# A change to a kernel

A Trainium2 kernel in Tile. Each change is traced through the code before it is run; then its result is given, and at the end why.

## The inputs

From the reference program:

~~~python
D_MODEL = 1024
BATCH = 1
SEQ = 256
DEPTH = 1
GRID_W = 64
CTX_LEN = 256
ATTN_WIDTH = 512
N_HEADS = 8
N_KV_HEADS = 2
HEAD_DIM = ATTN_WIDTH // N_HEADS
KV_REP = N_HEADS // N_KV_HEADS
KV_WIDTH = N_KV_HEADS * HEAD_DIM
CONV_WIDTH = D_MODEL - ATTN_WIDTH
CONV_HEADS = 8
CONV_K = 3
MIX_WIDTH = ATTN_WIDTH + CONV_WIDTH
IN_COLS = ATTN_WIDTH + 2 * KV_WIDTH + 3 * CONV_WIDTH
ROPE_THETA = 10000.0
ROPE_AXIS_DIM = HEAD_DIM // 2
ROPE_FREQS = ROPE_AXIS_DIM // 2
Q_BLOCK = 128
N_GROUPS = 4
EXPERTS_PER_GROUP = 8
N_EXPERTS = N_GROUPS * EXPERTS_PER_GROUP
TOP_K = 2
D_EXPERT = 768
MOE_BLOCK = 128
N_MOD = 6
EPS = 1e-6
CHUNK = 64
D_FF = 2816
FFN_RES_WEIGHT = 0.5
ADA_SUBLAYERS = 3
ADA_WIDTH = ADA_SUBLAYERS * 3 * D_MODEL
MLA_HEADS = 8
MLA_Q_RANK = 256
MLA_KV_RANK = 128
MLA_NOPE = 64
MLA_ROPE = 32
MLA_V = 64
CA_HEADS = 8
CA_HEAD_DIM = 64
CA_LEFT_CHUNKS = 8
CA_BAND = CA_LEFT_CHUNKS + 1
MAX_REL_DIST = 256
CA_WIDTH = CA_HEADS * CA_HEAD_DIM
NEG_INF = -1e30
def setup_inputs(seed=0):
    out = dict(first_inputs(seed))
    for name, value in second_inputs(seed + 1).items():
        if name != "x":
            out[name + "_2"] = value
    return out
def setup_inputs(seed=0):
    import zlib
    import numpy as np
    out = dict(_drawn_inputs(seed))
    spreads = {}
    factors = {'norm1_g': 4.949,
     'q_norm_g': 8.0,
     'k_norm_g': 8.0,
     'attn_out_g': 6.32,
     'conv_out_g': 8.0,
     'norm2_g': 4.715,
     'final_g': 2.836,
     'mla_q_norm_2': 8.0,
     'mla_kv_norm_2': 2.829,
     'rel_bias_2': 4.384,
     'ffn2_norm_2': 3.848}
    for name, (base, spread) in spreads.items():
        noise = np.random.default_rng([zlib.crc32(name.encode()), seed]).standard_normal(out[name].shape)
        drawn = base * np.exp(spread * noise) if base else spread * noise
        out[name] = __import__('jax').numpy.asarray(drawn.astype(out[name].dtype))
    for name, factor in factors.items():
        out[name] = (out[name] * factor).astype(out[name].dtype)
    return out
~~~

## The kernel

This version passes the check below. Parts that the changes do not touch are left out, as marked.

~~~python
import math
from contextlib import ExitStack
import numpy as np
import concourse.bass as bass
import concourse.tile as tile
from concourse import mybir
from concourse.bass import ds
from concourse._compat import with_exitstack
F32 = mybir.dt.float32
F32R = mybir.dt.float32r
I32 = mybir.dt.int32
AF = mybir.ActivationFunctionType
OP = mybir.AluOpType
AX = mybir.AxisListType
PSUM = bass.MemoryType.PSUM
DRAM = bass.MemoryType.DRAM
P = 128
D = 1024
KD = D // P
T = 256
# ... lines 21 to 59 left out
    I = inputs
# ... lines 61 to 89 left out
def tile_kernel(ctx: ExitStack, tc: tile.TileContext, A: dict, out: bass.AP):
    nc = tc.nc
    SB = dict(reuse_waits="tile")
    psum = {}
    def cut(**tags):
# ... lines 95 to 99 left out
        psum["pool"] = psum["stack"].enter_context(
            tc.tile_pool(name="psum_" + "_".join(tags), bufs=1, space=PSUM, **SB))
# ... lines 102 to 106 left out
    def mm_bank(name="mm"):
# ... lines 108 to 111 left out
    def split(hi, lo, src, eng=None):
        nc.scalar.copy(hi, src)
        (eng or nc.vector).tensor_tensor(lo, src, hi.bitcast(F32), op=OP.subtract)
# ... lines 115 to 118 left out
    keep = ctx.enter_context(tc.tile_pool(name="keep", bufs=1))
    small = ctx.enter_context(tc.tile_pool(name="small", bufs=2))
# ... lines 121 to 134 left out
    ones = keep.tile([P, P], F32, name="ones")
    nc.gpsimd.memset(ones, 1.0)
# ... lines 137 to 139 left out
    X = keep.tile([P, 2, D], F32, name="X")
# ... lines 141 to 146 left out
    def wide(shape, tag, name=None):
        return wides["pool"].tile(shape, F32, tag=tag, bufs=dict(tmp=2, dg=4, full=2, sq=4)[tag], name=name or tag)
    def load_part(pool, W, part):
        raws = []
        for q in range(2):
# ... lines 152 to 154 left out
            raws.append(raw)
        return raws
# ... lines 157 to 160 left out
    def gemv_steps(raws, sT, bias=None, R=None):
        ps = mm_bank("gv")
        if R is None:
            R = wide([P, 512], "tmp", "R")
        if bias is not None:
            r, row = bias
            for j in range(4):
                nc.tensor.matmul(ps[32 * j:32 * j + 32, :256], ones[r:r + 1, 0:32], row[:, 256 * j:256 * j + 256],
                                 start=True, stop=False, tile_position=(r, 32 * j))
        for k in range(KD):
            for j in range(4):
                nc.tensor.matmul(ps[32 * j:32 * j + 32, :256], sT[:, k, :],
                                 raws[k // 4][:, k % 4, 256 * j:256 * j + 256],
                                 start=(bias is None and k == 0), stop=(k == KD - 1), tile_position=(0, 32 * j))
# ... lines 175 to 177 left out
    def all_sums(acc):
        ps = mm_bank("gv")
        R = wide([P, 512], "tmp", "R")
        for j in range(4):
            nc.tensor.matmul(ps[32 * j:32 * j + 32, :256], ones[:, 0:32], acc[:, 256 * j:256 * j + 256],
                             start=True, stop=True, tile_position=(0, 32 * j))
# ... lines 184 to 192 left out
    def gemv_mod(R, dst, b, g=None, col=0):
        nc.vector.tensor_tensor(jh(dst), gemv_cols(R)[:, :, col:col + 97:32], jh(b), op=OP.add)
        if g is not None:
            nc.vector.scalar_tensor_tensor(dst, dst, 1.0, g, op0=OP.add, op1=OP.mult)
    def gemv_modp(R, dst, b, g=None):
        R, m = R[:, 0:256], R[:, 256:512]
        qk = lambda a: a.rearrange("p (q k) -> p q k", k=KD)
        nc.vector.tensor_tensor(qk(m), qk(R), ka("dsel")[:, :, None].to_broadcast([P, 32, KD]), op=OP.mult)
        nc.vector.tensor_reduce(dst, m.rearrange("p (q k) -> p k q", k=KD), axis=AX.X, op=OP.add)
        nc.vector.tensor_tensor(dst, dst, b, op=OP.add)
        if g is not None:
# ... lines 204 to 207 left out
    def row_sums_steps(raws, s, acc, brow=None):
        nc.scalar.activation(acc, raws[0][:, 0], AF.Copy, scale=s[:, 0:1])
        if brow is not None:
            r, row = brow
            nc.vector.tensor_tensor(acc[r:r + 1], acc[r:r + 1], row, op=OP.add)
        for k in range(1, KD):
            nc.vector.scalar_tensor_tensor(acc, raws[k // 4][:, k % 4], s[:, k:k + 1], acc, op0=OP.mult, op1=OP.add)
# ... lines 215 to 220 left out
    def sum_bcast_steps(acc):
        for n in range(2):
            ns = slice(512 * n, 512 * n + 512)
            ps = mm_bank("bc")
            nc.tensor.matmul(ps, ones, acc[:, ns], start=True, stop=True)
            nc.scalar.copy(acc[:, ns], ps)
            yield n
    def keep_warm(n, src, bank=acc_bank):
        ps = bank("warm")
        for i in range(n):
            nc.tensor.matmul(ps[:, 0:src.shape[-1]], ident, src, start=True, stop=True)
    dry = small.tile([P, 1], F32, name="dry", bufs=1)
    junk = small.tile([P, 512], mybir.dt.bfloat16, name="junk", bufs=1)
    def sumsq(dst, src):
        nc.scalar.activation(junk[:, 0:src.shape[-1]], src, AF.Square, accum_out=dst)
    def diag(r):
        dg = wide([P, P], "dg")
        nc.vector.tensor_scalar(dg, ident, r, None, op0=OP.mult)
        return dg
    def row_rstd(x, r=None):
        s2 = small.tile([P, 2], F32, tag="s2", bufs=4, name="s2")
        if r is None:
            r = small.tile([P, 1], F32, tag="rs", bufs=4, name="rs")
        sumsq(s2[:, 0:1], x[:, 0:512])
        nc.vector.tensor_scalar(s2[:, 0:1], s2[:, 0:1], 1.0 / D, EPS, op0=OP.mult, op1=OP.add)
        sumsq(s2[:, 1:2], x[:, 512:1024])
        nc.scalar.activation(r, s2[:, 1:2], AF.Sqrt, bias=s2[:, 0:1], scale=1.0 / D)
        nc.vector.reciprocal(r, r)
        return r
    def scale_split(hi, lo, src, sc, sh, pool_lo=False):
        full = wide([P, T], "full")
        nc.scalar.activation(hi, src, AF.Identity, bias=sh, scale=sc)
        nc.vector.tensor_scalar(full, src, sc, sh, op0=OP.mult, op1=OP.add)
        (nc.gpsimd if pool_lo else nc.vector).tensor_tensor(lo, full, hi.bitcast(F32), op=OP.subtract)
    def norm_banks(*tags):
        return [bank(tag, "xT") for tag in tags]
    def norm_T(banks, x, t, n, s2=None):
        if s2 is not None:
            sumsq(s2[:, t, n:n + 1], x[:, t, 512 * n:512 * n + 512])
        for k in range(4 * n, 4 * n + 4):
            o = (k % 2) * T + t * P
            nc.tensor.transpose(banks[k // 2][:, o:o + P], x[:, t, k * P:(k + 1) * P], ident)
    def rstd(r, s2, t):
        nc.vector.tensor_scalar(s2[:, t, 0:1], s2[:, t, 0:1], 1.0 / D, EPS, op0=OP.mult, op1=OP.add)
# ... lines 265 to 271 stand in the diff
        fulls = []
        for k in range(KD + 1):
            if k < KD:
                full = wide([P, T], "full")
                o = (k % 2) * T
                nc.vector.scalar_tensor_tensor(full, banks[k // 2][:, o:o + T], scol[:, k:k + 1], rbs,
                                               op0=OP.mult, op1=OP.mult)
                nc.scalar.activation(hi[:, k], full, AF.Identity, bias=bcol[:, k:k + 1])
                fulls.append(full)
            if k:
                j = k - 1
                nc.vector.scalar_tensor_tensor(lo[:, j], fulls[j], bcol[:, j:j + 1], hi[:, j].bitcast(F32),
                                               op0=OP.add, op1=OP.subtract)
    g_keep = ctx.enter_context(tc.tile_pool(name="g_keep", bufs=1, **SB))
    GT2 = g_keep.tile([P, D], F32, name="GT2")
    GS2 = g_keep.tile([P, D], F32, name="GS2")
    SH2 = g_keep.tile([P, D], F32, name="SH2")
    G1 = g_keep.tile([P, D], F32, name="G1")
    R5 = GT2[:, 768:1024]
    gs2p = g_keep.tile([P, KD], F32, name="gs2p")
    sh2p = g_keep.tile([P, KD], F32, name="sh2p")
    rs = g_keep.tile([P, 2], F32, name="rs")
    open_wide()
    st_ak = ExitStack()
    ak = st_ak.enter_context(tc.tile_pool(name="ak", bufs=1, **SB))
    wgr = ak.tile([P, KD, 36], F32, name="wgr")
    Lc = ak.tile([P, 36], F32, name="Lc")
    def ka(name):
        o, n = _COLS[name]
        return KA[:, o - N_KEEP:o - N_KEEP + n]
    GT1 = G1
    R4 = GS2[:, 0:512]
# ... lines 304 to 308 left out
    KA = ak.tile([P, CONST.shape[1] - N_KEEP], F32, name="KA")
# ... lines 310 to 313 left out
    vtok = GT2[:, T:T + 512].rearrange("p (a d) -> p a d", a=4)
    rinv = GT2[:, 0:T]
# ... lines 316 to 321 left out
    nc.sync.dma_start(X, A["x"][0].rearrange("(t p) d -> p t d", p=P))
# ... lines 323 to 329 left out
    nc.vector.tensor_copy(sT2, sc2_[:, :, None].to_broadcast([P, KD, 32]))
    for i in range(2):
        nc.vector.tensor_copy(sT1[:, :, 16 * i:16 * i + 16], S24[:, 8 * i:8 * i + 8, None].to_broadcast([P, 8, 16]))
    big = a1.tile([P, 16, T], F32, name="big")
    xT = big.rearrange("p (k s) t -> p k s t", s=2)
    for s_, src in ((0, C), (1, X)):
        dg = [diag(row_rstd(src[:, t])) for t in range(2)]
        for k in range(0, KD, 2):
            ps = mm_bank("xT")
            for kk in range(2):
                for t in range(2):
                    nc.tensor.matmul(ps[:, kk * T + t * P:kk * T + (t + 1) * P],
                                     src[:, t, (k + kk) * P:(k + kk + 1) * P], dg[t], start=True, stop=True)
            nc.scalar.copy(xT[:, k:k + 2, s_], ps.rearrange("p (k t) -> p k t", k=2))
    cols = a1.tile([P, 2, 2, KD], F32, name="cols")
    for part in range(2):
        R = gemv(parts.pop(part), sT1)
        v = gemv_cols(R)
        keep_warm((28, 14)[part], R[:, 0:P], mm_bank)
# ... lines 349 to 374 left out
    def head_stats(tiles, pool):
        ps = mm_bank("hs")
        for i, sq in enumerate(tiles):
            nc.tensor.matmul(ps[32 * i:32 * i + 32, :T], ka("ind"), sq, start=True, stop=True,
                             tile_position=(0, 32 * i))
# ... lines 380 to 383 left out
    def head_bcast(i, n):
        ps = mm_bank("hb")
        nc.tensor.matmul(ps[:, :T], ka(f"bsel{i}")[0:32 * n], rinv[0:32 * n], start=True, stop=True)
        return ps[:, :T]
    def square(src, eng=None):
        sq = wide([P, T], "sq")
        if eng is None:
# ... lines 391 to 394 left out
    def rope(dst, src, cos, sin, pool):
        ps = mm_bank("sw")
# ... lines 397 to 409 left out
    for i, h in ((0, hx), (1, hc)):
        kvs = [mm_bank("kv") for s_ in range(2)]
# ... lines 412 to 423 left out
    def q_tile(i):
        ps = mm_bank("q")
# ... lines 426 to 430 left out
    def q_stack(i, src):
        for half in range(2):
            nat, oth = slice(64 * half, 64 * half + 64), slice(64 - 64 * half, 128 - 64 * half)
            nc.scalar.copy(qs_[nat, 4 * half + i], src[nat])
            nc.vector.tensor_tensor(qs_[oth, 4 * half + i], src[nat], qs_[nat, 4 * half + i].bitcast(F32),
                                    op=OP.subtract)
# ... lines 437 to 439 left out
    def k_stack(c, src):
        cs = slice(c * T, (c + 1) * T)
        for half in range(2):
            nat, oth = slice(64 * half, 64 * half + 64), slice(64 - 64 * half, 128 - 64 * half)
            nc.scalar.copy(khh[nat, half, cs], src[nat])
            nc.scalar.copy(khh[oth, half, cs], src[nat])
            nc.vector.tensor_tensor(klz[nat, half, cs], src[nat], khh[nat, half, cs].bitcast(F32), op=OP.subtract)
    for half in range(2):
        oth = slice(64 - 64 * half, 128 - 64 * half)
        nc.vector.tensor_scalar(klz[oth, half], ones[oth, 0:1].to_broadcast([64, 512]), 0.0, None, op0=OP.mult)
# ... lines 450 to 476 left out
    for g in (1, 2, 0):
        raw = raw_g.pop(g)
        for i in range(4):
# ... lines 480 to 483 left out
            ps = mm_bank("g")
# ... lines 485 to 522 left out
    def load_wo(q, n):
        ns = slice(n * 512, (n + 1) * 512)
# ... lines 525 to 552 left out
    cut(S=3, o=1, tp=2, mm=2)
    st_at = ExitStack()
    at = st_at.enter_context(tc.tile_pool(name="at", bufs=1, **SB))
    sqs, pes, PTs = [], [], []
    def scores(i, t, half):
        S = bank("S", "S")
# ... lines 559 to 563 left out
        nc.vector.tensor_reduce(nm[:, 0:1], S, axis=AX.X, op=OP.max, negate=True)
        nc.vector.tensor_tensor(nm[:, 0:1], nm[:, 0:1], r, op=OP.mult)
        pe = at.tile([P, 512], F32, tag="pe", bufs=4, name="pe")
        nc.scalar.activation(pe, S, AF.Exp, bias=nm[:, 0:1], scale=r, accum_out=nm[:, 1:2])
# ... lines 568 to 586 left out
    ws = KA[:, oc:oc + KD * 36].rearrange("p (k n) -> p k n", k=KD)
# ... lines 588 to 590 left out
    def meanwhile():
        yield from merge_steps(cv, 4, "conv_out_g", cv_sq)
        for n in range(2):
            ps = mm_bank("g1")
# ... lines 595 to 599 left out
        nc.vector.tensor_tensor(ws, wgr, sh2c[:, :, None].to_broadcast([P, KD, 36]), op=OP.mult)
        gemv_mod(R4, gs2c, gcol("b_mod4"), gcol("norm2_g"))
        gemv_modp(R4, gs2p, gcol("b_mod4p"), gcol("norm2_gp"))
        nc.vector.tensor_tensor(wgr, wgr, gs2c[:, :, None].to_broadcast([P, KD, 36]), op=OP.mult)
        yield
        rows = row_sums_steps(parts.pop(6), sc2_, SH2)
        for k in gemv_steps(parts.pop(5), sT1, brow(3), R5):
            if k is not None:
                next(rows, None)
            yield
        ps = mm_bank("lc")
        for k in range(KD):
            nc.tensor.matmul(ps[:, 0:36], ones, ws[:, k], start=(k == 0), stop=(k == KD - 1))
# ... lines 613 to 616 left out
    more = meanwhile()
# ... lines 618 to 630 left out
    def add_acc(t, n, acc, gate, scale=1.0, eng=nc.vector):
        ns = slice(n * 512, (n + 1) * 512)
        tmp = wide([P, 512], "tmp")
        nc.vector.scalar_tensor_tensor(tmp, acc, scale, gate[:, ns], op0=OP.mult, op1=OP.mult)
        eng.tensor_tensor(X[:, t, ns], X[:, t, ns], tmp, op=OP.add)
# ... lines 636 to 638 left out
    def logits(n):
        if n == 0:
            Lp.extend((mm_bank("Lp"), bank("o", "Lp")))
        for t in range(2):
            sumsq(s2[:, n, t:t + 1], X[:, t, 512 * n:512 * n + 512])
        for t in range(2):
            ps = tp_bank("xT2")
            for kk in range(4):
                k = 4 * n + kk
                nc.tensor.transpose(ps[:, kk * P:(kk + 1) * P], X[:, t, k * P:(k + 1) * P], ident)
# ... lines 649 to 657 left out
    for n in range(2):
        ns = slice(n * 512, (n + 1) * 512)
        accs = [bank("S", f"wo{t}") for t in range(2)]
        ws = []
        for a, k in enumerate(order):
# ... lines 663 to 665 left out
            ws.append((a, k, wh, wl))
            if a != 6:
                for t in range(2):
                    ts = slice(t * P, (t + 1) * P)
                    for b, kk, wh, wl in ws:
                        mm3(accs[t], mhi[:, kk, ts], mlo[:, kk, ts], wh, wl, b == 0, b == 7)
                ws = []
            if n == 1 and a == 2:
                logits(0)
            elif n == 1 and a == 5:
                logits_mm(0)
                nc.scalar.activation(dry, X[:, 1, 0:1], AF.Sqrt, bias=eps, scale=0.0)
# ... lines 678 to 715 left out
    B = tabs.tile([P, 8, T], F32, name="B")
    COS = tabs.tile([P, T], F32, name="COS")
    SIN = tabs.tile([P, T], F32, name="SIN")
    m_keep = st_e.enter_context(tc.tile_pool(name="m_keep", bufs=1, **SB))
    slot = m_keep.tile([P, 2, 32], F32, name="slot")
    Wt = m_keep.tile([P, 2, 32], F32, name="Wt")
# ... lines 722 to 725 left out
    me = st_e.enter_context(tc.tile_pool(name="me", bufs=2, **SB))
# ... lines 727 to 734 left out
    keep_warm(12, X[:, 1, 0:P], mm_bank)
# ... lines 736 to 738 left out
    V.tensor_reduce(m1g[:, :, :, None], ge(Le), axis=AX.X, op=OP.max)
    V.tensor_reduce(gmax, Lg, axis=AX.X, op=OP.max)
    V.tensor_tensor(ge(eq), ge(Le), m1g[:, :, :, None].to_broadcast([P, 2, 4, 8]), op=OP.is_equal)
    V.tensor_tensor(eg, Lg, gmax.to_broadcast([P, 2, 4]), op=OP.is_equal)
    V.tensor_tensor(ge(eq), ge(eq), rev[:, None, None, 24:32].to_broadcast([P, 2, 4, 8]), op=OP.mult)
    V.tensor_tensor(eg, eg, rev[:, None, 0:4].to_broadcast([P, 2, 4]), op=OP.mult)
    V.tensor_reduce(vm[:, :, :, None], ge(eq), axis=AX.X, op=OP.max)
    V.tensor_reduce(vg, eg, axis=AX.X, op=OP.max)
    V.tensor_tensor(ge(A1), ge(eq), vm[:, :, :, None].to_broadcast([P, 2, 4, 8]), op=OP.is_equal)
    V.tensor_tensor(ne, eg, vg.to_broadcast([P, 2, 4]), op=OP.not_equal)
    other = ne[:, :, :, None].to_broadcast([P, 2, 4, 8])
    V.scalar_tensor_tensor(ge(Lm), other, NEG, ge(Le), op0=OP.mult, op1=OP.add)
    V.scalar_tensor_tensor(L2, A1, 2 * NEG, Lm, op0=OP.mult, op1=OP.add)
    V.tensor_reduce(m2, L2, axis=AX.X, op=OP.max)
    for t in range(2):
        V.scalar_tensor_tensor(eq[:, t], L2[:, t], m2[:, t], rev, op0=OP.is_equal, op1=OP.mult)
    V.tensor_reduce(v2, eq, axis=AX.X, op=OP.max)
# ... lines 756 to 758 left out
    rk = mm_bank("rk")
    nc.tensor.matmul(rk[:, 0:32], kc("tri"), A12[:, 0], start=True, stop=True)
    nc.tensor.matmul(rk[:, 32:64], kc("tri"), A12[:, 1], start=True, stop=False)
    nc.tensor.matmul(rk[:, 32:64], ones, A12[:, 0], start=False, stop=True)
    V.scalar_tensor_tensor(slot, A12, -1000.0, rk[:, 0:64].rearrange("p (t e) -> p t e", t=2), op0=OP.mult, op1=OP.add)
    def weights():
        for t in range(2):
            nc.tensor.matmul(rk[:, 64:96], ones, A12[:, t], start=(t == 0), stop=(t == 1))
        e4, gw, m1, e2, w1, W2, cm = (st(n) for n in (4, 1, 1, 1, 1, 32, 1))
        V.tensor_tensor(e4, Lg, gmax.to_broadcast([P, 2, 4]), op=OP.subtract)
        nc.scalar.activation(e4, e4, AF.Exp)
        V.tensor_reduce(m1, Lm, axis=AX.X, op=OP.max)
        V.tensor_tensor(e2, m2, m1, op=OP.subtract)
        nc.scalar.activation(e2, e2, AF.Exp)
        V.tensor_reduce(gw, e4, axis=AX.X, op=OP.add)
        V.reciprocal(gw, gw)
        V.tensor_scalar(w1, e2, 1.0, None, op0=OP.add)
        V.reciprocal(w1, w1)
        V.tensor_tensor(w1, w1, gw, op=OP.mult)
        V.tensor_tensor(e2, e2, w1, op=OP.mult)
        V.tensor_tensor(A12, A12, A1m, op=OP.subtract)
        V.tensor_tensor(Wt, A1m, w1.to_broadcast([P, 2, 32]), op=OP.mult)
        V.tensor_tensor(W2, A12, e2.to_broadcast([P, 2, 32]), op=OP.mult)
        V.tensor_tensor(Wt, Wt, W2, op=OP.add)
        cm = cm[:, 0]
        V.tensor_reduce(cm, rk[:, 64:96], axis=AX.X, op=OP.max)
        V.tensor_scalar(cm, cm, -16.5, 1.0 / 32, op0=OP.add, op1=OP.mult)
        V.tensor_copy(nblk, cm)
    FG = SH2
    yas = [GS2, G1]
    macc = [[acc_bank(f"macc{t}{n}") for n in range(2)] for t in range(2)]
    Xp = X.rearrange("p t (q k) -> p t k q", k=KD)
    def prep(g):
        oh = me.tile([P, 2, 4, 32], F32, name="oh")
        ohr = me.tile([P, 2, 4, 32], F32, name="ohr", bufs=1)
        for t in range(2):
            nc.vector.tensor_tensor(oh[:, t], slot[:, t, 4 * g:4 * g + 4, None].to_broadcast([P, 4, 32]),
                                    iota[:, None, :].to_broadcast([P, 4, 32]), op=OP.is_equal)
            nc.vector.tensor_scalar(ohr[:, t], oh[:, t], rs[:, t:t + 1], None, op0=OP.mult)
        xg = me.tile([P, KD, P], F32, name="xg", bufs=1)
        for n in range(2):
            ps = mm_bank("xg")
            for kk in range(4):
                k = 4 * n + kk
                for t in range(2):
                    nc.tensor.matmul(ps[:, kk * P:(kk + 1) * P], Xp[:, t, k], ohr[:, t],
                                     start=(t == 0), stop=(t == 1))
# ... lines 806 to 813 stand in the diff
            nc.tensor.transpose(tp[:, t * P:(t + 1) * P], oh[:, t].rearrange("p a s -> p (a s)"), ident)
        nc.vector.tensor_copy(ws, tp[:, :T])
        return ws
    def load_bias():
        rb = A["rel"]
        nc.sync.dma_start(B, bass.AP(tensor=rb.tensor, offset=rb.offset, ap=[[1, P], [512, 8], [1, T]]))
    def turn_bias():
        for h in range(0, 8, 2):
            ps = mm_bank("bw")
            nc.tensor.matmul(ps, kc("anti"), B[:, h:h + 2].rearrange("p h t -> p (h t)"), start=True, stop=True)
            nc.vector.tensor_copy(B[:, h:h + 2], ps.rearrange("p (h t) -> p h t", h=2))
        nc.vector.tensor_tensor(B[:, :, 192:256], B[:, :, 192:256],
                                kc("mask")[:, None, :].to_broadcast([P, 8, 64]), op=OP.add)
    def angles():
        V = nc.vector
        pi = GT2[:, 0:T].bitcast(I32)
        pos = A["positions_2"]
        nc.sync.dma_start(pi, bass.AP(tensor=pos.tensor, offset=pos.offset, ap=[[0, P], [1, T]]))
        ang, n = COS, SIN
        V.tensor_copy(ang, pi)
        V.tensor_scalar(ang, ang, kc("invf"), None, op0=OP.mult)
        V.tensor_scalar(n, ang, 1.0 / (2 * math.pi), None, op0=OP.mult)
        V.tensor_copy(pi, n)
        V.tensor_copy(n, pi)
        c1 = 6.28125
        c2 = float(np.float32(math.floor((2 * math.pi - c1) * 2 ** 20) / 2 ** 20))
        c3 = 2 * math.pi - c1 - c2
        for c in (c1, c2, c3):
            V.scalar_tensor_tensor(ang, n, -c, ang, op0=OP.mult, op1=OP.add)
        V.tensor_scalar(ang, ang, 3.1415925, -3.1415925, op0=OP.min, op1=OP.max)
        nc.scalar.activation(SIN, ang, AF.Sin)
        V.tensor_scalar(SIN, SIN, kc("sgn"), None, op0=OP.mult)
        V.scalar_tensor_tensor(ang, ang, -1.0, ang, op0=OP.mult, op1=OP.max)
        V.tensor_scalar(ang, ang, -1.0, math.pi / 2, op0=OP.mult, op1=OP.add)
        nc.scalar.activation(COS, ang, AF.Sin)
    def load_fg():
        nc.sync.dma_start(FG, A["final_g"][None, :].to_broadcast([P, D]))
    tables = {1: load_bias, 2: load_fg, 3: turn_bias, 4: angles}
    keep_warm(6, slot.rearrange("p t e -> p (t e)"), mm_bank)
    nxt = prep(0)
    weights()
    for g in range(8):
        xg, oh = nxt
        ya = yas[g % 2]
        for a in range(4):
            e = 4 * g + a
# ... lines 860 to 871 stand in the diff
            for t in range(2):
                for n in range(2):
# ... lines 874 to 883 stand in the diff
    nc.scalar.activation(dry, work[1][:, 0, 0:1], AF.Sqrt, bias=eps, scale=0.0)
    st_e.close()
    open_wide()
    r1 = tabs.tile([P, 2], F32, name="r1")
    tail(ctx, tc, nc, A, out, dict(
        X=X, small=small, kc=kc, ident=ident, gcol=gcol, sc2_=sc2_, row_sums=row_sums, sum_cols=sum_cols, sum_bcast=sum_bcast, B=B, COS=COS, SIN=SIN,
# ... lines 890 to 896 stand in the diff
            row = w(k)
            for j in range(4):
# ... lines 899 to 904 stand in the diff
                            gu[:, 192:384].rearrange("p (c b) -> p c b", b=6), op=OP.mult)
    nc.vector.transpose(hT.rearrange("p b c -> p (b c)"), h.rearrange("p b c -> p (b c)"))
    y = mm_bank("y")
    for b in range(6):
        row = wd(b)
# ... lines 910 to 915 stand in the diff
def overflow(tc, nc, places, nblk, A, Xp, rs, gs2p, sh2p, slot, Wt, iota, ident, macc, gain, mm_bank, tp_bank):
    Wg, Wu, Wd = A["w_gate"][0], A["w_up"][0], A["w_down"][0]
    row, B, COS, SIN = places
    y = B[0:32, 0:4].rearrange("p h t -> p (h t)")
    xg = B[:, 4].rearrange("p (k s) -> p k s", k=KD)
    ws = B[0:32, 5]
    work = B[:, 6, 0:192], *(a.rearrange("p (b c) -> p b c", b=6) for a in (B[:, 7, 0:192], COS[:, 0:192]))
    base, sl, wt = SIN[:, 0:1], SIN[:, 2:4], SIN[:, 4:6]
    oh, ow, ohr = (SIN[:, 64 * i:64 * i + 64].rearrange("p (t s) -> p t s", t=2) for i in (1, 2, 3))
    n = nc.values_load(nblk[0:1, 0:1], min_val=0, max_val=7)
    with tc.If(n > 0):
        with tc.For_i(0, 32, 1) as e:
            nc.vector.memset(base, 0.0)
            with tc.For_i(0, n, 1):
                nc.vector.tensor_scalar(base, base, 32.0, None, op0=OP.add)
                nc.vector.tensor_scalar(sl, slot[:, :, ds(e, 1)].rearrange("p t e -> p (t e)"), base, None,
                                        op0=OP.subtract)
                nc.vector.tensor_copy(wt, Wt[:, :, ds(e, 1)].rearrange("p t e -> p (t e)"))
                for t in range(2):
                    nc.vector.tensor_scalar(oh[:, t], iota, sl[:, t:t + 1], None, op0=OP.is_equal)
                    nc.vector.tensor_scalar(ow[:, t], oh[:, t], wt[:, t:t + 1], None, op0=OP.mult)
                    nc.vector.tensor_scalar(ohr[:, t], oh[:, t], rs[:, t:t + 1], None, op0=OP.mult)
                ps = mm_bank("oxg")
                for k in range(KD):
                    for t in range(2):
                        nc.tensor.matmul(ps[:, 32 * k:32 * k + 32], Xp[:, t, k], ohr[:, t],
                                         start=(t == 0), stop=(t == 1))
                for k in range(KD):
                    nc.scalar.activation(xg[:, k], ps[:, 32 * k:32 * k + 32], AF.Identity, bias=sh2p[:, k:k + 1],
                                         scale=gs2p[:, k:k + 1])
                tp = tp_bank()
                for t in range(2):
                    nc.tensor.transpose(tp[0:32, t * P:(t + 1) * P], ow[:, t], ident)
                nc.vector.tensor_copy(ws, tp[0:32, :T])
                def rows(W, w):
                    v = W[ds(e, 1)].rearrange("e (p k) n -> p (e k) n", p=P)
                    def load(k):
                        piece = row[:, 0:w]
# ... lines 954 to 956 left out
                expert(nc, work, mm_bank, xg, rows(Wg, 768), rows(Wu, 768), rows(Wd, D),
                       [y[:, 256 * j:256 * j + 256] for j in range(4)], gain)
                for t in range(2):
                    for c in range(2):
                        nc.tensor.matmul(macc[t][c], ws[:, t * P:(t + 1) * P], y[:, c * 512:(c + 1) * 512],
                                         start=False, stop=False)
def tail(ctx, tc, nc, A, out, H):
    SB, X, small, B, COS, SIN = (H[n] for n in ("SB", "X", "small", "B", "COS", "SIN"))
    kc, ident, gcol, eps = H["kc"], H["ident"], H["gcol"], H["eps"]
    norm_banks, norm_T, norm_rows, norm_out, rstd, sumsq, ones = (H[n] for n in (
        "norm_banks", "norm_T", "norm_rows", "norm_out", "rstd", "sumsq", "ones"))
    rope, mm3, split, diag, square, add_acc = (H[n] for n in ("rope", "mm3", "split", "diag", "square", "add_acc"))
    mm_bank, tp_bank, acc_bank, load_cols = (H[n] for n in ("mm_bank", "tp_bank", "acc_bank", "load_cols"))
    cut, bank = H["cut"], H["bank"]
# ... lines 971 to 975 left out
    mods, G1, G2 = H["mods"], H["G1"], H["GT2"]
# ... lines 977 to 1015 left out
    def gate_up(w, banks=None):
        if banks is None:
            pg = mm_bank("pg")
# ... lines 1019 to 1028 left out
    def ffn(Wi, Wo, gate, plan, rate, then, first=None, pre=None, last=None):
        with tc.tile_pool(name="ffn", bufs=2, side="right", **SB) as fp:
            accs = [[acc_bank(f"dn{t}{n}") for n in range(2)] for t in range(2)]
            raws = {}
            places = dict(wh=([P, KD, 2, P], F32R), sg=([P, T], F32), gh=([P, T], F32R), gl=([P, T], F32R),
                          rawd=([P, 2, D], F32), dh=([P, D], F32R), dl=([P, D], F32R), wl=([P, KD, 2, P], F32R))
            order = places if pre is None else ("wh", "wl", "rawd", "sg", "gh", "gl", "dh", "dl")
# ... lines 1036 to 1038 left out
            def load(c, raw=None):
# ... lines 1040 to 1042 left out
                raws[c] = raw, rd
            def wtile():
                return ftile("wh"), ftile("wl")
            def split_up(w, c, f, s, eng=None):
                split(w[0][:, :, s], w[1][:, :, s], raws[c][0][:, :, s, f * P:(f + 1) * P], eng)
            ahead_of = {}
            def up_w(c, f):
                if f == 0:
                    load(c)
                wt = ahead_of[c, f] = wtile()
                for s in range(2):
                    split_up(wt, c, f, s)
            def up(c, f, between=None):
                if pre is not None and c == 0 and 2 * f < len(pre[1]):
                    pg = pre[1][2 * f:2 * f + 2]
                else:
                    if (c, f) not in ahead_of:
                        up_w(c, f)
                    wt = ahead_of.pop((c, f))
                    pg = gate_up([(wt[0][:, :, s], wt[1][:, :, s]) for s in range(2)], ("acc", "acc") if c + f == 0 else None)
                if c + f == 0:
                    up_w(*((0, 1) if pre is None else (1, 0)))
                if between is not None:
                    between()
                sg, gh, gl = ftile("sg"), ftile("gh"), ftile("gl")
                nc.scalar.activation(sg, pg[0], AF.Silu)
                V.tensor_tensor(sg, sg, pg[1], op=OP.mult)
                split(gh, gl, sg)
                if between is not None:
                    nc.scalar.activation(dry, sg[:, 0:1], AF.Sqrt, bias=eps, scale=0.0)
                return gh, gl
            def down_w(c, f):
                dh, dl = ftile("dh"), ftile("dl")
                split(dh, dl, raws[c][1][:, f])
                return dh, dl
            def down(c, f, gh, gl, dh, dl, t, n):
                ts, ns = slice(t * P, (t + 1) * P), slice(n * 512, (n + 1) * 512)
                mm3(accs[t][n], gh[:, ts], gl[:, ts], dh[:, ns], dl[:, ns],
                    c == 0 and f == 0, c == 10 and f == 1)
            if pre is None:
                wt = ahead_of[0, 0] = wtile()
# ... lines 1084 to 1091 stand in the diff
            else:
                load(0, pre[0])
            todo, extra, sums, ws, more = [], None, [], [], []
            def ending():
                ws.extend(down_w(*d) for d in ((10, 0), (10, 1)))
                if last is not None:
                    more.append(last(wtile))
                    next(more[0])
            for c in range(11):
                for f in range(2):
                    todo.append((c, f) + up(c, f, ending if c + f == 11 else None))
                    if len(todo) > 1 and c + f < 11:
                        d = todo.pop(0)
                        w = down_w(*d[0:2])
                        for t in range(2):
                            for n in range(2):
                                down(*d, *w, t, n)
                    for done in sums:
                        done()
                    sums.clear()
                    if c == 1 and f == 0 and first is not None:
                        first()
                    if c == 9 and f == 1 and last is not None:
                        first_mix.append(load_cols(0, 416, W, ring))
                    if c > 0:
                        extra = extra or ada(plan, fp)
                        for i in range(rate):
                            done = next(extra, None)
                            if done:
                                sums.append(done)
            for m in more:
                next(m)
            with tc.manual_schedule(engines=CHAIN):
                for t in range(2):
                    for n in range(2):
                        for d, w in zip(todo, ws):
                            down(*d, *w, t, n)
                        add_acc(t, n, accs[t][n], gate, 0.5, nc.gpsimd if last is None and t == 0 else V)
# ... lines 1130 to 1132 left out
    macc, FG, wide, r1, dry, keep_warm = (H[n] for n in ("macc", "FG", "wide", "r1", "dry", "keep_warm"))
    rt = small.tile([P, 2], F32, name="rt", bufs=1)
# ... lines 1135 to 1138 left out
    def closing():
        for t in range(2):
            V.tensor_scalar(X[:, t], X[:, t], r1[:, t:t + 1], None, op0=OP.mult)
    def ahead(t, n, tags=("mm", "mm", "mm", "tp"), rb="acc"):
# ... lines 1143 to 1145 left out
        norm_T(nb["banks"], X, t, n, s2)
        if i in {}:
            keep_warm({}[i], X[:, t, 512 * n:512 * n + 128])
        if i == 2:
            rstd(rt[:, 0:1], s2, 0)
        elif i == 3:
            nb["rb"] = bank(rb, "rb")
            norm_rows(nb["rb"], rt[:, 0:1], 0)
            rstd(rt[:, 1:2], s2, 1)
            norm_rows(nb["rb"], rt[:, 1:2], 1)
            keep_warm(14, X[:, t, 512 * n:512 * n + 128])
            nb["i"] = -1
    def mixed(scol, bcol):
        norm_out(nb["banks"], nb["rb"], scol, bcol, hh, hl)
    W = A["w_in_2"][0]
    first_mix = []
    def lead(wtile):
# ... lines 1163 to 1166 left out
        for k in range(KD):
            split(kv4[0][:, k], kv4[1][:, k], raw[:, k, None, 384:416].to_broadcast([P, 4, 32]))
# ... lines 1169 to 1180 left out
            first_mix.append(ps)
    run = ffn(A["ffn1_w_in_2"][0], A["ffn1_w_out_2"][0], G1, [
        ("gate", 2, G1), ("cols", 3, 2, None), ("cols", 4, 3, "mix_norm_2"), ("gate", 5, G2), ("cols", 6, 4, None),
        ("cols", 7, 5, "ffn2_norm_2")], 3, ahead, closing, last=lead)
    next(run)
    next(run)
    with tc.manual_schedule(engines=CHAIN):
        banks = norm_banks("mm", "mm", "mm", "tp")
        def start(t, n):
            ns = slice(n * 512, (n + 1) * 512)
            V.tensor_tensor(X[:, t, ns], macc[t][n], FG[:, ns], op=OP.mult)
            sumsq(sa[:, t, n:n + 1], macc[t][n])
            norm_T(banks, X, t, n)
        def sq_v(t):
            sq = wide([P, 512], "tmp")
            V.scalar_tensor_tensor(sq, X[:, t, 512:1024], 1.0, X[:, t, 512:1024], op0=OP.mult, op1=OP.mult,
                                   accum_out=s2[:, t, 1:2])
        def sums(t):
            a, b = sa[:, t, 0:1], sa[:, t, 1:2]
            V.tensor_tensor(a, a, b, op=OP.add)
            V.tensor_scalar(b, a, EPS / D, EPS * EPS, op0=OP.mult, op1=OP.add)
            V.scalar_tensor_tensor(b, s2[:, t, 1:2], 1.0 / D, b, op0=OP.mult, op1=OP.add)
            nc.scalar.activation(rt[:, t:t + 1], s2[:, t, 0:1], AF.Sqrt, bias=b, scale=1.0 / D)
        start(0, 0)
        start(0, 1)
        sq_v(0)
        sumsq(s2[:, 0, 0:1], X[:, 0, 0:512])
        start(1, 0)
        sums(0)
        start(1, 1)
        sq_v(1)
        sumsq(s2[:, 1, 0:1], X[:, 1, 0:512])
# ... lines 1213 to 1220 stand in the diff
            nc.scalar.activation(r1[:, t:t + 1], sa[:, t, 0:1], AF.Sqrt, bias=eps, scale=1.0 / D)
        V.reciprocal(r1, r1)
    tc.no_sync_barrier()
    next(run, None)
    cut(acc=3, mm=2, po=1, tp=2)
    st_mp = ExitStack()
    mp = st_mp.enter_context(tc.tile_pool(name="mix", bufs=1, **SB))
    oB = [mp.tile([P, 4, T], F32R, name=n) for n in ("oBh", "oBl")]
    cq = mp.tile([P, 4, T], F32, name="cq")
    ck = mp.tile([P, 4, T], F32, name="ck")
    sga = mp.tile([P, KD, T], F32, name="sga")
    vA, vB = (H[n].rearrange("p (t n) -> p t n", t=2) for n in ("GS2", "SH2"))
    def wpair(shape=(KD, P)):
        return [mp.tile([P] + list(shape), F32R, tag=t, bufs=3, name=t) for t in ("wh", "wl")]
    def project(raw, c, dst, M=P):
        for i in range(M // P):
            wh, wl = wpair()
            split(wh, wl, raw[:, :, c + i * P:c + (i + 1) * P])
            for k in range(KD):
                mm3(dst[:, i * T:(i + 1) * T], wh[:, k], wl[:, k], hh[:, k], hl[:, k], k == 0, k == KD - 1)
    def halves(ps):
        return ps.rearrange("p (a t) -> p a t", a=2)
    def fillers():
        for dst, c0 in ((cq, 416), (ck, 928)):
            raw = load_cols(c0, 512, W, ring)
            for i in range(2):
                ps = acc_bank("cqk")
                project(raw, 256 * i, ps, 256)
                nc.scalar.activation(dst[:, 2 * i:2 * i + 2], halves(ps), AF.Copy, scale=0.125 if dst is cq else 1.0)
                yield
        raw = load_cols(1440, 512, W, ring)
        ps = [acc_bank("cv") for t in range(2)]
        for k in range(0, KD, 2):
            wh, wl = wpair((2, 512))
            split(wh, wl, raw[:, k:k + 2])
            for kk in range(2):
                for t in range(2):
                    ts = slice(t * P, (t + 1) * P)
# ... lines 1259 to 1297 left out
    ps = mm_bank("lm")
    nc.tensor.matmul(ps[:, :T], ones, square(lat[:, 2], nc.gpsimd), start=True, stop=True)
    sq = [square(lat[:, i], nc.gpsimd) for i in range(2)]
    for t in range(2):
        for i in range(2):
            nc.tensor.matmul(ps[:, T + t:T + t + 1], sq[i][:, t * P:(t + 1) * P], ones[:, 0:1],
# ... lines 1304 to 1315 left out
    for i in range(2):
        ps = acc_bank("qp")
        for k in range(2):
            for a in range(4):
                nc.tensor.matmul(ps[32 * a:32 * a + 32, :T], uq[:, k, 4 * i + a, 64:96], lat[:, k],
                                 start=(k == 0), stop=(k == 1), tile_position=(0, 32 * a))
# ... lines 1322 to 1327 left out
    for i in range(4):
        ps = acc_bank("qn")
        for k in range(2):
            for a in range(2):
                nc.tensor.matmul(ps[64 * a:64 * a + 64, 0:T], uq[:, k, 2 * i + a, 0:64], lat[:, k],
                                 start=(k == 0), stop=(k == 1), tile_position=(0, 64 * a))
        for a in range(2):
            nc.tensor.matmul(ps[64 * a:64 * a + 64, T:2 * T], ukv[:, 2 * i + a, 0:64], lat[:, 2],
                             start=True, stop=True, tile_position=(0, 64 * a))
# ... lines 1337 to 1345 left out
    SEG = ((0, slice(0, P)), (1, slice(P, P + T)))
    def weigh(i, score, bias, scale=None):
        pes = []
        for a in range(2):
            h = 2 * i + a
            S = mm_bank("S")
# ... lines 1352 to 1357 left out
            V.tensor_reduce(m3[:, 0:3], src.rearrange("p (a k) -> p a k", a=3), axis=AX.X, op=OP.max, negate=True)
            V.tensor_tensor(m3[:, 1:2], m3[:, 1:2], m3[:, 2:3], op=OP.min)
            if scale is not None:
                V.tensor_tensor(m3[:, 0:2], m3[:, 0:2], scale, op=OP.mult)
            for t, cs in SEG:
                nc.scalar.activation(pe[:, cs], src[:, cs], AF.Exp, bias=m3[:, t:t + 1],
                                     scale=1.0 if scale is None else scale[:, t:t + 1],
# ... lines 1365 to 1370 left out
    def attend(i, pes, v, o):
# ... lines 1372 to 1380 left out
        for kt in range(2):
            for a in range(2):
                h = 2 * i + a
                hp = slice(64 * a, 64 * a + 64)
                if kt == 0:
                    nc.tensor.matmul(po[hp, 0:T], v[:, 0, h * 64:h * 64 + 64], PTs[a][:, 0:T],
                                     start=True, stop=False, tile_position=(0, 64 * a))
                else:
                    nc.tensor.matmul(po[hp, P:T], v[:, 1, h * 64:h * 64 + 64], PTs[a][:, T:384],
                                     start=False, stop=True, tile_position=(0, 64 * a))
# ... lines 1391 to 1402 left out
    def score_b(h):
        hp = slice(64 * (h % 2), 64 * (h % 2) + 64)
# ... lines 1405 to 1422 left out
    for br, (Wb, o) in enumerate(((A["w_branch_a_2"][0], oA), (A["w_branch_b_2"][0], oB))):
        raw = ring.tile([P, 4, D], F32, tag="raw", name="raw")
        nc.sync.dma_start(raw, Wb.rearrange("(k p) n -> p k n", p=P))
        for i in range(4):
# ... lines 1427 to 1433 left out
            ii = slice(2 * i, 2 * i + 2)
# ... lines 1435 to 1438 left out
    raws = []
    for n in range(2):
        raw = ring.tile([P, KD, 512], F32, tag="raw", name="raw")
        nc.sync.dma_start(raw, A["w_out_2"][0][:, 512 * n:512 * n + 512].rearrange("(k p) n -> p k n", p=P))
        raws.append(raw)
    pre = [load_up(A["ffn2_w_in_2"][0], 0), []]
    for n in range(2):
        accs = [acc_bank(f"wo{t}") for t in range(2)]
        ws = []
        for k in range(0, KD, 2):
            wh, wl = wpair((2, 512))
            split(wh, wl, raws[n][:, k:k + 2])
            ws += [(k + kk, wh[:, kk], wl[:, kk]) for kk in range(2)]
            if n == 1 and k == KD - 4:
                continue
            for t in range(2):
                ts = slice(t * P, (t + 1) * P)
                for kk, wh, wl in ws:
                    mm3(accs[t], hh[:, kk, ts], hl[:, kk, ts], wh, wl, kk == 0, kk == KD - 1)
            ws = []
# ... lines 1459 to 1475 left out
    fg = H["GT2"]
    def close(t, n):
        ns = slice(512 * n, 512 * n + 512)
        sumsq(s2[:, t, n:n + 1], X[:, t, ns])
        if t == 1:
            rstd(rt[:, n:n + 1], s2, n)
            if n == 0:
                nc.gpsimd.tensor_tensor(X[:, t, ns], X[:, t, ns], fg[:, ns], op=OP.mult)
        if t + n == 2:
            for i in range(2):
                r = rt[:, i:i + 1]
                V.reciprocal(r, r)
                for m in (1, 0):
                    ms = slice(512 * m, 512 * m + 512)
                    if i == 1 and m == 0:
                        nc.scalar.activation(X[:, i, ms], X[:, i, ms], AF.Copy, scale=r)
                    else:
                        V.scalar_tensor_tensor(X[:, i, ms], X[:, i, ms], r, fg[:, ms], op0=OP.mult, op1=OP.mult)
                    nc.sync.dma_start(out[0, i * P:(i + 1) * P, ms], X[:, i, ms])
    nc.scalar.dma_start(fg, A["final_norm_2"][None, :].to_broadcast([P, D]))
# ... lines 1496 to 1522 left out
~~~

## The check

Each version is built for the chip and then run in the instruction-level simulator with its race detector on. The run must end, and the outputs must be finite and agree with the reference within bounds. A version can fail by a data race, a semaphore race, a deadlock, NaN or inf, wrong values, a read of memory that it has not written, or a refusal by the build. The simulator fills memory that was never written with NaN and refuses most reads of bytes that still belong to an earlier tile. Tile gives a tile its slot at its first write; tiles of one tag take their slots in the order in which the code first writes them, while other ready work may be reordered; a deadlock over slots is found when the kernel is built.

## Change 1, to the kernel above

~~~diff
--- before.py
+++ after.py
@@ -265,7 +265,9 @@
         nc.scalar.activation(r, s2[:, t, 1:2], AF.Sqrt, bias=s2[:, t, 0:1], scale=1.0 / D)
     def norm_rows(rb, r, t):
         nc.vector.reciprocal(r, r)
-        nc.tensor.matmul(rb[:, t * P:(t + 1) * P], ones, diag(r), start=True, stop=True)
+        dg = diag(r)
+        nc.tensor.matmul(rb[:, t * P:(t + 1) * P], ones, dg, start=True, stop=True)
+        return dg
     def norm_out(banks, rb, scol, bcol, hi, lo):
         rbs = wide([P, T], "sq", "rbs")
         nc.scalar.copy(rbs, rb[:, 0:T])
@@ -806,8 +808,12 @@
                 nc.scalar.activation(xg[:, k], ps[:, kk * P:(kk + 1) * P], AF.Identity, bias=sh2p[:, k:k + 1],
                                      scale=gs2p[:, k:k + 1])
         return xg, oh
-    def back(g, oh):
-        nc.gpsimd.tensor_tensor(oh, oh, Wt[:, :, 4 * g:4 * g + 4, None].to_broadcast([P, 2, 4, 32]), op=OP.mult)
+    def back(g, oh, one=None):
+        if one is not None:
+            for t in range(2):
+                nc.vector.tensor_copy(oh[:, t], one[:, t, None].to_broadcast([P, 4, 32]))
+        else:
+            nc.gpsimd.tensor_tensor(oh, oh, Wt[:, :, 4 * g:4 * g + 4, None].to_broadcast([P, 2, 4, 32]), op=OP.mult)
         ws = me.tile([P, T], F32, name="ws")
         tp = tp_bank()
         for t in range(2):
@@ -860,12 +866,22 @@
             wg, wu, wd = (lambda k, h=[pieces.pop(0) for i in range(2)], n=n: h[k // n][:, k % n]
                           for n in (4, 4, 3))
             work = me.tile([P, 192], F32, name="sg"), *(me.tile([P, 6, 32], F32, name=n) for n in ("h", "hT"))
+            last = e == 31
             expert(nc, work, mm_bank, xg[:, :, 32 * a:32 * a + 32], wg, wu, wd,
-                   [ya[32 * a:32 * a + 32, 256 * j:256 * j + 256] for j in range(4)], R5)
+                   None if last else [ya[32 * a:32 * a + 32, 256 * j:256 * j + 256] for j in range(4)], R5,
+                   yl if last else None, (lambda n: keep_warm(n, X[:, 1, 0:P], mm_bank)) if last else None)
             for i in range(6):
                 load_piece()
             if a == 1:
                 ws = back(g, oh)
+                if g == 7:
+                    ws4 = back(g, me.tile([P, 2, 4, 32], F32, name="oh"), oh[:, :, 3])
+                    yl = me.tile([P, T], F32, name="xg", bufs=1)
+            if g == 7 and a == 2:
+                for t in range(2):
+                    for n in range(2):
+                        nc.tensor.matmul(macc[t][n], ws[0:96, t * P:(t + 1) * P],
+                                         ya[0:96, n * 512:(n + 1) * 512], start=False, stop=False)
             if a == 3 and g < 7:
                 nxt = prep(g + 1)
         if g == 2:
@@ -874,10 +890,22 @@
                     nc.tensor.matmul(macc[t][n], ident, X[:, t, n * 512:(n + 1) * 512], start=False, stop=False)
         if g in tables:
             tables[g]()
+        if g == 7:
+            for i in range(2):
+                if i:
+                    keep_warm(1, yl[:, 0:P], mm_bank)
+                for t in range(2):
+                    for n in range(2):
+                        j = 2 * n + (t + i) % 2
+                        js = slice(32 * j, 32 * j + 32)
+                        nc.tensor.matmul(macc[t][n][:, 256 * (j % 2):256 * (j % 2) + 256],
+                                         ws4[js, t * P:(t + 1) * P], yl[js], start=False, stop=(i == 1),
+                                         tile_position=(32 * j, 0))
+            break
         for t in range(2):
             for n in range(2):
                 nc.tensor.matmul(macc[t][n], ws[:, t * P:(t + 1) * P], ya[:, n * 512:(n + 1) * 512],
-                                 start=(g == 0), stop=(g == 7))
+                                 start=(g == 0), stop=False)
         if g == 0:
             overflow(tc, nc, (SH2, B, COS, SIN), nblk, A, Xp, rs, gs2p, sh2p, slot, Wt, iota, ident, macc, R5,
                      mm_bank, tp_bank)
@@ -890,7 +918,7 @@
         load_part=load_part, ones=ones, row_rstd=row_rstd, norm_T=norm_T, norm_banks=norm_banks, norm_rows=norm_rows, norm_out=norm_out, rstd=rstd, sumsq=sumsq, rope=rope, mm3=mm3, split=split, mm_bank=mm_bank,
         tp_bank=tp_bank, acc_bank=acc_bank, eps=eps, load_cols=load_cols, SB=SB, diag=diag, macc=macc, dry=dry, keep_warm=keep_warm, FG=FG, wide=wide, r1=r1,
         sh_f1=sh_f1, sc_f1=sc_f1, square=square, mods=mods, G1=G1, GT2=GT2, GS2=GS2, SH2=SH2, add_acc=add_acc, cut=cut, bank=bank))
-def expert(nc, work, mm_bank, xg, wg, wu, wd, dsts, gain):
+def expert(nc, work, mm_bank, xg, wg, wu, wd, dsts, gain, whole=None, warm=None):
     gu = mm_bank("gu")
     for s, w in ((0, wg), (1, wu)):
         for k in range(KD):
@@ -899,6 +927,8 @@
                 nc.tensor.matmul(gu[32 * j:32 * j + 32, 192 * s:192 * s + 192], xg[:, k],
                                  row[:, 192 * j:192 * j + 192], start=(k == 0), stop=(k == KD - 1),
                                  tile_position=(0, 32 * j))
+            if warm and k in (3, 7):
+                warm(10)
     sg, h, hT = work
     nc.scalar.activation(sg, gu[:, 0:192], AF.Silu)
     nc.vector.tensor_tensor(h.rearrange("p b c -> p c b"), sg.rearrange("p (c b) -> p c b", b=6),
@@ -910,6 +940,11 @@
         for j in range(4):
             nc.tensor.matmul(y[32 * j:32 * j + 32, 0:256], hT[:, b], row[:, 256 * j:256 * j + 256],
                              start=(b == 0), stop=(b == 5), tile_position=(0, 32 * j))
+        if warm and b == 2:
+            warm(5)
+    if whole is not None:
+        nc.vector.tensor_tensor(whole, y[:, 0:256], gain, op=OP.mult)
+        return
     for j in range(4):
         nc.vector.tensor_tensor(dsts[j], y[32 * j:32 * j + 32, 0:256],
                                 gain[32 * j:32 * j + 32], op=OP.mult)
@@ -1084,8 +1119,9 @@
                 load(0)
                 yield
                 nc.gpsimd.tensor_copy(wt[0][:, :, 0], raws[0][0][:, :, 0, 0:P])
-                nc.gpsimd.tensor_tensor(wt[1][:, :, 0], raws[0][0][:, :, 0, 0:P], wt[0][:, :, 0].bitcast(F32),
-                                        op=OP.subtract)
+                for k in range(0, KD, 2):
+                    nc.gpsimd.tensor_tensor(wt[1][:, k:k + 2, 0], raws[0][0][:, k:k + 2, 0, 0:P],
+                                            wt[0][:, k:k + 2, 0].bitcast(F32), op=OP.subtract)
                 yield
                 split_up(wt, 0, 0, 1, nc.gpsimd)
                 yield
@@ -1213,8 +1249,7 @@
         rb = acc_bank("rb")
         norm_rows(rb, rt[:, 0:1], 0)
         sums(1)
-        norm_rows(rb, rt[:, 1:2], 1)
-        keep_warm(24, X[:, 1, 512:640])
+        keep_warm(8, norm_rows(rb, rt[:, 1:2], 1))
         next(run)
         norm_out(banks, rb, H["sc_f1"], H["sh_f1"], hh, hl)
         for t in range(2):
~~~

### Trace

**Step 1. Hunks in order.**
- `norm_rows` names its `diag(r)` tile `dg` (tag "dg", bufs 4, [P,P]) and returns it.
- `back` gains `one`. With it, two vector copies fill `oh` from one expert's columns; otherwise the gpsimd multiply runs. Tags "ws" and the tp bank are used as before.
- Expert loop: e=31 gets `whole=yl`, no `dsts`, and a `warm` callback on mm banks. At g=7, a=1 there are `ws4`, one more "oh" tile and `yl` (tag "xg", bufs 1, [P,256]). At g=7, a=2 there are K=96 matmuls into the four macc banks.
- End of g=7: eight row-tile matmuls into macc with one `keep_warm` in the middle, then `break`; the general matmuls now carry `stop=False`.
- `expert`: new parameters, warm calls, and one whole evacuation.
- `ffn` start: one gpsimd subtract becomes four over k pairs.
- Tail: `keep_warm(24, X...)` becomes `keep_warm(8, dg)`.

**Step 2. `norm_rows` and the tail `keep_warm`.** `dg` is [128,128], so `src.shape[-1]` is 128 and the output is `ps[:, 0:128]` in an acc bank. Both uses of the returned tile come after `nc.vector.tensor_scalar(dg, ident, r, ...)` wrote it. Does the longer life of `dg` block its tag? The only extra readers are the eight matmuls right after, and four buffers serve two calls. The acc slot for "warm" was needed before too, and every macc reader (`start(1, 1)`) stands earlier in the chain. Only the matmul count and source change.

**Step 3. `back(g, oh, oh[:, :, 3])`.** `oh` is [P,2,4,32], so `one` is [P,2,32]; `one[:, t, None]` is [P,1,32], broadcast to [P,4,32], which fits `oh[:, t]`. Is `one` already weighted? `ws = back(g, oh)` ran first and multiplied `oh` in place by `Wt`, and the vector copy reads those bytes later, a dependence Tile tracks. After the transposes, `ws4[32j+s, t*128+p]` is expert 31's weight for token p in slot s, the same for all four j. That is what `ws4[js, ...]` needs.

**Step 4. Slots of "oh" and "ws", two each.** "oh" order ends prep(6), prep(7), the new tile. The new one takes prep(6)'s slot, whose last readers are back(6)'s transposes. "ws" order ends back(6), back(7), `ws4`. The slot for `ws4` is back(6)'s, last read by the macc matmuls at the end of g=6. Both releases precede in the code, so no cycle forms.

**Step 5. `yl` on tag "xg", one slot.** `yl` is created at a=1 while prep(7)'s `xg` is still needed at a=2 and a=3. Is that a deadlock or an overwrite? The slot is given at the first write, `nc.vector.tensor_tensor(whole, y[:, 0:256], gain, ...)` in expert 31. That write needs `y`, which needs `hT`, `gu` and hence the last reads of `xg`. The old tile's last reader therefore comes before the new tile's first writer. No prep(8) asks for the tag, by `a == 3 and g < 7`.

**Step 6. Whole evacuation.** `y[32j+s, c]` holds slot s, column 256j+c, from `y[32 * j:32 * j + 32, 0:256]`. All 128 partitions and 256 columns are written by the four column tiles. `gain` is `R5 = GT2[:, 768:1024]`, [128,256], previously sliced by the same 32j rows. There is one PSUM input, one SBUF input and an SBUF output, which is legal. Could `angles` spoil `R5`? It writes `GT2[:, 0:T]`, columns 0 to 255 only.

**Step 7. K=96 matmuls.** At g=7, `ya = yas[1]`, and experts 28, 29, 30 write rows 0:32, 32:64, 64:96. The matmuls stand after `expert` for a=2, so all 96 rows are fresh; `ws` exists since a=1. Rows 96:128, holding older data, are excluded on both operands. With `start=False` they add onto bits set by the g=0 `start=True` matmuls over the full banks.

**Step 8. Row-tile matmuls.** `j = 2 * n + (t + i) % 2`.
- i=0: (0,0) j=0; (0,1) j=2; (1,0) j=1; (1,1) j=3.
- i=1: (0,0) j=1; (0,1) j=3; (1,0) j=0; (1,1) j=2.

The output columns are `256 * (j % 2)` in bank n = j//2, so global column 256j. Each (t, j) occurs once, so all eight (t, j) pairs are covered and expert 31 is counted once. K=32 operands start at partition 32j and match `tile_position=(32 * j, 0)`. The Trainium skill's TensorE page lists tile (32i, 0) for small K, so the form is legal.

**Step 9. Collision between row tiles.** The Trainium skill's PSUM page says two TensorE writes from different row tiles of one tiling mode into one bank and quadrant collide, and queue order alone does not save them. Bank macc[0][0] gets row tile 0, then row tile 32. Within one i, the four writes go to four different banks. Between i=0 and i=1 stands `keep_warm(1, yl[:, 0:P], mm_bank)`, a K=128 matmul that occupies every row group. It must follow the i=0 streams through each row group, and every i=1 stream must follow it. Could scheduling move it? It needs `yl` and an mm slot; the bank of `y` is free once `yl` is written, so it is ready with its neighbours and keeps code order. The K=96 matmuls are not in the tiling mode of these K=32 ones.

**Step 10. Flags.** `stop=(i == 1)` falls on half of each bank's columns. The PSUM page says `last_mm` has no observable effect and allows a synchronised mid-group read. The value is complete either way.

**Step 11. Warm calls in `expert`.** The mm tag order is gu, four warms, y, a warm, then the last warm. gu stays open across the four warms. Would a rotating slot stop on gu? Slots come from a free pool, and `rk` is likewise held over a warm and two "xg" banks before `weights()`. The cut's bank count is left out, but two mm slots suffice. Each warm writes its own bank with `start=True`, so gu's bits are untouched, and it reads `X`, fully written.

**Step 12. Loop exit and gpsimd split.** `break` skips only the macc matmuls and the g=0 overflow. `work` remains bound for the later `dry` activation. The pairs k=0,2,4,6 cover the eight k with unchanged indices, and `wt[0]` is written by the copy above.

**Step 13. Weighing.** No fault was found. The riskiest access is the second row-tile write into each macc bank, closed by `keep_warm(1, yl[:, 0:P], mm_bank)`. Next comes `yl` in the slot of `xg`, closed by its first write depending on `y`. The forecast is a pass, with some doubt left for unseen bank counts and for scheduling around that separator.

Verdict before the run: it passes the check (chance of passing: 83 in 100).

### Result

The version failed with a data race.

~~~text
PsumBankConflict: PSUM bank conflict (core 0): PE WRITE(macc00_2147) and the earlier PE WRITE(macc00_2147) both use PSUM bank 3, partitions 0-31, and nothing orders them: the earlier instruction is PE instruction #4176 and engine PE is only synchronized with PE instructions through #4175. PSUM collision: two Tensor Engine matmuls from different row tiles (stationary operands at SBUF partitions 0 and 32, tiling mode 32x128) write the same PSUM bank quadrant (partitions 0-127 and 0-127) without ordering. The PE array runs different row tiles of one tiling mode concurrently; on trn2 this is NRT error 1004 (PSUM_COLLISION) at 4 or more fp32 columns per matmul and silently wrong sums at 1-2 columns.
Prior Instruction I-6370 :  PE Matmult wait:S[DVE_49]>=558 out=[dt.float32@macc00_2147_set:[[512, 128], [1, 256]]] in=[dt.float32@xg_6118_set:[[256, 32], [1, 256]], dt.float32@ws_6113_set:[[256, 32], [1, 128]]] start_tensor_calc=False stop_tensor_calc=False tile_size=(32, 128) tile_position=(0, 0) 
Current Instruction I-6376 :  PE Matmult out=[dt.float32@macc00_2147_set+256:[[512, 128], [1, 256]]] in=[dt.float32@xg_6118_set+8192:[[256, 32], [1, 256]], dt.float32@ws_6113_set+8192:[[256, 32], [1, 128]]] start_tensor_calc=False stop_tensor_calc=True tile_size=(32, 128) tile_position=(32, 0)  update:S[PE_49]+=6
~~~

## Why change 1 failed

Another version passed the same check. Against the failing version:

~~~diff
--- before.py
+++ after.py
@@ -868,15 +868,20 @@
             work = me.tile([P, 192], F32, name="sg"), *(me.tile([P, 6, 32], F32, name=n) for n in ("h", "hT"))
             last = e == 31
             expert(nc, work, mm_bank, xg[:, :, 32 * a:32 * a + 32], wg, wu, wd,
-                   None if last else [ya[32 * a:32 * a + 32, 256 * j:256 * j + 256] for j in range(4)], R5,
-                   yl if last else None, (lambda n: keep_warm(n, X[:, 1, 0:P], mm_bank)) if last else None)
+                   None if last else [ya[32 * a:32 * a + 32, 256 * j:256 * j + 256] for j in range(4)],
+                   g5 if last else R5, yl if last else None, (lambda n: keep_warm(n, X[:, 1, 0:P], mm_bank)) if last else None)
             for i in range(6):
                 load_piece()
             if a == 1:
                 ws = back(g, oh)
                 if g == 7:
                     ws4 = back(g, me.tile([P, 2, 4, 32], F32, name="oh"), oh[:, :, 3])
-                    yl = me.tile([P, T], F32, name="xg", bufs=1)
+                    yl, g5 = me.tile([P, 512], F32, name="xg", bufs=1), GT2[:, 0:512]
+                    for s in range(4):
+                        for i in range(2):
+                            j = s // 2 * 2 + i
+                            nc.vector.tensor_copy(g5[32 * s:32 * s + 32, 256 * i:256 * i + 256],
+                                                  R5[32 * j:32 * j + 32])
             if g == 7 and a == 2:
                 for t in range(2):
                     for n in range(2):
@@ -891,16 +896,11 @@
         if g in tables:
             tables[g]()
         if g == 7:
-            for i in range(2):
-                if i:
-                    keep_warm(1, yl[:, 0:P], mm_bank)
-                for t in range(2):
-                    for n in range(2):
-                        j = 2 * n + (t + i) % 2
-                        js = slice(32 * j, 32 * j + 32)
-                        nc.tensor.matmul(macc[t][n][:, 256 * (j % 2):256 * (j % 2) + 256],
-                                         ws4[js, t * P:(t + 1) * P], yl[js], start=False, stop=(i == 1),
-                                         tile_position=(32 * j, 0))
+            for t in range(2):
+                for n in range(2):
+                    ss = slice(64 * n, 64 * n + 64)
+                    nc.tensor.matmul(macc[t][n], ws4[ss, t * P:(t + 1) * P], yl[ss], start=False, stop=True,
+                                     tile_position=(64 * n, 0))
             break
         for t in range(2):
             for n in range(2):
@@ -935,16 +935,22 @@
                             gu[:, 192:384].rearrange("p (c b) -> p c b", b=6), op=OP.mult)
     nc.vector.transpose(hT.rearrange("p b c -> p (b c)"), h.rearrange("p b c -> p (b c)"))
     y = mm_bank("y")
+    if whole is not None:
+        for b in range(6):
+            row, i = wd(b), b % 2
+            for n in range(2):
+                s = 2 * n + i
+                nc.tensor.matmul(y[32 * s:32 * s + 32], hT[:, b], row[:, 512 * n:512 * n + 512],
+                                 start=(b < 2), stop=(b >= 4), tile_position=(0, 32 * s))
+            if b == 2:
+                warm(4)
+        nc.vector.tensor_tensor(whole, y, gain, op=OP.mult)
+        return
     for b in range(6):
         row = wd(b)
         for j in range(4):
             nc.tensor.matmul(y[32 * j:32 * j + 32, 0:256], hT[:, b], row[:, 256 * j:256 * j + 256],
                              start=(b == 0), stop=(b == 5), tile_position=(0, 32 * j))
-        if warm and b == 2:
-            warm(5)
-    if whole is not None:
-        nc.vector.tensor_tensor(whole, y[:, 0:256], gain, op=OP.mult)
-        return
     for j in range(4):
         nc.vector.tensor_tensor(dsts[j], y[32 * j:32 * j + 32, 0:256],
                                 gain[32 * j:32 * j + 32], op=OP.mult)
~~~

The eight closing matmuls put two row tiles into each bank. For `macc[0][0]`, `j = 2 * n + (t + i) % 2` gives j=0 at i=0 and j=1 at i=1, so `tile_position=(32 * j, 0)` is (0, 0), then (32, 0). These are I-6370 and I-6376: 32x128 tiles writing columns 0 and 256 onward of bank 3 across 128 partitions. I-6376 prints no wait, and PE is synchronized with its own instructions only through #4175; I-6370 is #4176.

The deciding rule is in the message and the PSUM page: different row tiles of one mode must not use a bank at once, and software must synchronize them. Tile gives two TensorE writes queue order only, which does not suffice across row tiles. `keep_warm(1, yl[:, 0:P], mm_bank)` adds matmul work but no semaphore wait on the i=0 matmuls.

The repair makes one K=64 matmul per bank, with `tile_position=(64 * n, 0)`: each `macc[t][n]` sees one row tile. The new `y` strips, `g5` and 512-column `yl` let that matmul add even and odd `b`. This cures the pairing.

On a chip, unsynchronized pairs give error 1004 at this width. Whether the full-array matmul between them would keep these apart is not run and no page says, so harm is unclear.

The trace in hindsight. Step 9 went wrong. It named the exact hazard for `macc[0][0]` ("row tile 0, then row tile 32") and said queue order does not save the writes. It then closed it with `keep_warm(1, yl[:, 0:P], mm_bank)`, assuming that this matmul "must follow the i=0 streams through each row group". In-order issue and completion were turned into non-overlap by an argument about the array.

The printed code showed no such wait: the separator writes another bank and reads `yl`, so no semaphore makes an i=1 matmul wait on an i=0 matmul. The TensorE page's in-order starts and ends do not exclude overlap of tiles, which it reports as starting about 4 ns apart.

Step 13 repeated the mistake by calling the access closed. Recounting step 8 confirms its j table, so the pairing it lists is the one reported. The trace named no second fault.

To carry over. When small-K matmuls accumulate into one PSUM bank, list the row tile of every write per bank; two row tiles of one mode that write the same bank quadrant need a wait or an explicit drain between them, or separate banks, and a full-array matmul between them is not accepted as ordering by the check.
